# A change to a kernel

A Trainium2 kernel in raw Bass. Each change is traced through the code before it is run; then its result is given, and at the end why.

## The inputs

From the reference program:

~~~python
D_MODEL = 1024
BATCH = 1
SEQ = 256
DEPTH = 2
D_FF = 3 * D_MODEL
FFN_CONV = 3
N_BRANCH = 3
LRU_WIDTH = D_MODEL // 2
LRU_BLOCKS = 8
LRU_BLOCK_DIM = LRU_WIDTH // LRU_BLOCKS
LRU_CONV = 4
LRU_C = 8.0
DIFF_HEADS = 4
DIFF_HEAD_DIM = D_MODEL // 16
DIFF_WIDTH = DIFF_HEADS * 2 * DIFF_HEAD_DIM
ROT_DIM = DIFF_HEAD_DIM // 4
ROPE_THETA = 500000.0
Q_BLOCK = 128
RWKV_HEAD_DIM = 64
RWKV_WIDTH = D_MODEL // 2
RWKV_HEADS = RWKV_WIDTH // RWKV_HEAD_DIM
DECAY_LORA = 64
AAA_LORA = 64
GATE_LORA = 128
MV_LORA = 32
RWKV_COLS = 3 * RWKV_WIDTH + DECAY_LORA + AAA_LORA + GATE_LORA
NORM_EPS = 1e-6
SUBLN_EPS = 1e-5
GN_EPS = 64e-5
O_LX = N_BRANCH * D_MODEL
O_LY = O_LX + LRU_WIDTH
O_Q = O_LY + LRU_WIDTH
O_K = O_Q + DIFF_WIDTH
O_V = O_K + DIFF_WIDTH
O_RW = O_V + DIFF_WIDTH
IN_COLS = O_RW + RWKV_COLS
kernel_name = "hybrid_rglru_diffattn_rwkv7_adaln_block"
~~~

The reference program's inputs, by name, type and shape:

~~~text
x: float32 [1, 256, 1024]
c: float32 [1, 1024]
positions: int32 [1, 256]
w_mod: float32 [2, 1024, 6144]
b_mod: float32 [2, 6144]
norm1_g: float32 [2, 1024]
norm2_g: float32 [2, 1024]
final_g: float32 [1024]
w_in: float32 [2, 1024, 7424]
w_merge_a: float32 [2, 512, 1024]
w_merge_b: float32 [2, 512, 1024]
w_merge_c: float32 [2, 512, 1024]
w_out: float32 [2, 1024, 1024]
lru_conv_w: float32 [2, 4, 512]
lru_conv_b: float32 [2, 512]
lru_wa: float32 [2, 8, 64, 64]
lru_ba: float32 [2, 8, 64]
lru_wx: float32 [2, 8, 64, 64]
lru_bx: float32 [2, 8, 64]
lru_lambda: float32 [2, 512]
diff_lq1: float32 [2, 64]
diff_lk1: float32 [2, 64]
diff_lq2: float32 [2, 64]
diff_lk2: float32 [2, 64]
diff_subln_g: float32 [2, 128]
rwkv_mu: float32 [2, 1792]
rwkv_w0: float32 [2, 512]
rwkv_w2: float32 [2, 64, 512]
rwkv_a0: float32 [2, 512]
rwkv_a2: float32 [2, 64, 512]
rwkv_g2: float32 [2, 128, 512]
rwkv_kk: float32 [2, 512]
rwkv_ka: float32 [2, 512]
rwkv_rk: float32 [2, 8, 64]
rwkv_lnx_g: float32 [2, 512]
rwkv_lnx_b: float32 [2, 512]
rwkv_v0: float32 [1, 512]
rwkv_v1: float32 [1, 1024, 32]
rwkv_v2: float32 [1, 32, 512]
rwkv_vmu: float32 [1, 32]
ffn_up: float32 [2, 1024, 6144]
ffn_conv_w: float32 [2, 3, 6144]
ffn_conv_b: float32 [2, 6144]
ffn_down: float32 [2, 3072, 1024]
~~~

## The kernel

This version passes the check below. Parts that the changes do not touch are left out, as marked.

~~~python
import math
from contextlib import ExitStack
import numpy as np
import concourse.bass as bass
from concourse import mybir
ALU = mybir.AluOpType
ACT = mybir.ActivationFunctionType
F32 = mybir.dt.float32
F32R = mybir.dt.float32r
I32 = mybir.dt.int32
AX_X = mybir.AxisListType.X
P = 128
D = 1024
S = 256
L = 2
KT = D // P
W = 512
WT = W // P
FT = 3 * D // P
CH = 64
NCH = S // CH
RW, LR, AT, GA, OU, UP, DN, PAIRS = 0, 7, 11, 17, 35, 39, 63, 75
# ... lines 23 to 27 left out
_NAMES = [("n1g", 8), ("n2g", 8), ("bmod", 48), ("mu", 14), ("w0", 4), ("a0", 4), ("v0", 4), ("ba", 4), ("bx", 4),
          ("kk", 4), ("ka", 4), ("rk", 4), ("lng", 4), ("lnb", 4), ("vmu", 1), ("sub", 1), ("cw", 16), ("cb", 4),
          ("lam", 4), ("fw", 144), ("fb", 48), ("fg", 8), ("cc", 8)]
COL, NP = {}, 0
for _n, _w in _NAMES:
    COL[_n] = NP
# ... lines 34 to 80 left out
def _emptied():
    count, out = [0] * 4, []
    for g in range(L * PAIRS):
# ... lines 84 to 88 left out
EMPTIED = _emptied()
# ... lines 90 to 118 left out
            other = 10 - other
    return steps
STEPS = solve_steps()
NSTEP = len(STEPS)
SOLVED = [int(n) for n in np.cumsum([1 if k in ("ak", "n", "nt") else 2 for k, _, _, _ in STEPS])]
def step_no(kind, par, v):
    return next(i for i, s in enumerate(STEPS) if s[:3] == (kind, par, v))
def trunk_kernel(nc, wmain, wmod, small, v1v2, params, consts, lqk, x_t, positions, y_t):
    ctx = ExitStack()
    with ctx:
        def sb(name, shape, dt=F32):
            return ctx.enter_context(nc.sbuf_tensor(name, shape, dt))
        def sem(name):
            return ctx.enter_context(nc.semaphore(name))
        X = sb("X", [P, KT, S])
        H = sb("H", [P, KT, S])
        at_h = nc.sbuf_base - KT * S * 4
        at_ring = nc.sbuf_base
        ring = sb("ring", [P, SLOTS, PAIR])
        mring = sb("mring", [P, 2, D])
# ... lines 139 to 145 stand in the diff
        SIN = sb("SIN", [P, S])
        at_g = nc.sbuf_base
        G = sb("G", [P, FT, S])
        at_r = nc.sbuf_base
        R = sb("R", [P, 24, S])
        at_k = nc.sbuf_base + WT * S * 4
        ZS = sb("ZS", [P, 12, S])
        at_ab = nc.sbuf_base
        AB = sb("AB", [P, WT, S])
        at_kk = nc.sbuf_base
        KK = sb("KK", [P, WT, S])
        GG = sb("GG", [P, WT, S])
        BON = sb("BON", [P, WT, S])
        E = sb("E", [P, WT, S])
        WY = sb("WY", [P, 2, W])
        at_y = nc.sbuf_base
        YA = sb("YA", [P, WT, S])
        YB = sb("YB", [P, WT, S])
        at_tk = nc.sbuf_base
        TK = sb("TK", [P, 16, S])
# ... lines 166 to 176 left out
        WC = sb("WC", [P, 2, D], F32R)
# ... lines 178 to 180 left out
        HG1 = sb("HG1", [P, 4, S], F32R)
# ... lines 182 to 187 left out
        RT = sb("RT", [P, S])
        CM = sb("CM", [P, NCOMP, CH])
        mod = sb("mod", [P, 12, KT])
        Acol = sb("Acol", [P, KT])
        ones = sb("ones", [P, P])
        sm = sb("sm", [P, 92])
# ... lines 194 to 197 left out
        ps = ctx.enter_context(nc.psum_tensor("ps", [P, 8, 512], F32))
        V_, K_, R_ = ZS[:, 0:4, :], ZS[:, 4:8, :], ZS[:, 8:12, :]
        LD, CUM = G[:, 14:18, :], G[:, 18:22, :]
        V1 = G[:, 22, :].rearrange("p (k m) -> p k m", k=KT)
# ... lines 202 to 223 left out
        def first_blocks(g):
            buf, i = ((G, g), (R, g - 3), (TK, g - 6))[(g >= 3) + (g >= 6)]
# ... lines 226 to 228 left out
        def col(l, name, i=0, n=1):
            return PR[:, l, COL[name] + i:COL[name] + i + n]
# ... lines 231 to 254 left out
        def gate_cols(r, t, half):
            return G[:, 8 * r + 4 * t + 2 * half:8 * r + 4 * t + 2 * half + 2, :].rearrange("p a b -> p (a b)")
# ... lines 257 to 268 left out
        def duo(b):
            return ps[:, b, :].rearrange("p (t s) -> p t s", t=2)
# ... lines 271 to 276 left out
        pair_done = sem("pair_done")
        bank_free = [sem(f"bank_free{i}") for i in range(4)]
# ... lines 279 to 284 left out
        step = sem("dve_step")
        astep = sem("act_step")
        lora_z, lora_t, lora_mm, lora_act = sem("lora_shifted"), sem("lora_activated"), sem("lora_products"), sem("lora_read")
        zv_up, zv_ready, vf_moved, v_ready = sem("value_lora_up"), sem("value_lora_shifted"), sem("v_first_moved"), sem("v_ready")
# ... lines 289 to 303 left out
        tk_mm, tk_ev = sem("operands_turned"), sem("operands_by_position")
        t_mm, t_ev, t_init, w1_mm, w1_ev = (sem("solve_products"), sem("solve_read"), sem("solve_begun"),
                                            sem("akv_summed"), sem("akv_ready"))
        zy_mm, zy_ev, rb_mm, rb_ev = sem("zy_summed"), sem("zy_ready"), sem("read_products"), sem("read_ready")
        gm_ready = sem("state_factors_ready")
        u_mm, u_ready, s_mm, st_ready, o_mm, o_ev = (sem("u_summed"), sem("u_ready"), sem("state_summed"),
                                                     sem("state_ready"), sem("out_summed"), sem("out_ready"))
        gn_mm, gn_c, gn_sq, gn_rt, yc_ready = (sem("norm_summed"), sem("centred"), sem("centred_squared"),
                                               sem("norm_rooted"), sem("yc_ready"))
        oh_ready, ol_ready, mh_ready, ml_ready = (sem("out_weights_high"), sem("out_weights_low"), sem("merged_high"),
                                                  sem("merged_low"))
        i_ready, s_masks = sem("identities_ready"), sem("masks_landed")
        hg_ready, hgl_ready = sem("gate_input_high_ready"), sem("gate_input_low_ready")
        wh_ready, wl_ready, chunk_done = sem("chunk_high_ready"), sem("chunk_low_ready"), sem("chunk_high_used")
        pool_low = sem("chunk_low_by_pool")
        yh_ready, yl_ready = sem("branch_high_ready"), sem("branch_low_ready")
        mt_mm = sem("merged_turned")
        ph_ready, pl_ready, p_half = sem("half_pair_high_ready"), sem("half_pair_low_ready"), sem("first_half_pair_done")
        kk_max = sem("kk_sum_bounded")
        ol_pool = sem("out_weights_low_by_pool")
# ... lines 324 to 329 stand in the diff
        gn_inv = sem("norm_inverse_root")
        mg_ready, merged = sem("two_branches_merged"), sem("merged_ready")
        cv_step = sem("first_taps_done")
        u_begun, cv_done, gl_done, g_ready = sem("conv_begun"), sem("conv_done"), sem("gelu_done"), sem("hidden_split")
        hi_ready, lo_ready, half_done = sem("weights_high_ready"), sem("weights_low_ready"), sem("half_pair_done")
        hh_ready, hl_ready, g_prod, gh_ready = (sem("input_high_ready"), sem("input_low_ready"), sem("hidden_multiplied"),
                                                sem("hidden_high_ready"))
        n_step, n_astep = [0], [0]
        def tick(n):
            n[0] += 1
            return 1
        block = ctx.enter_context(nc.Block())
        @block.sync
        def _(sp):
            sp.dma_start(PR[:, :, :], params).then_inc(s_pr, 16)
            sp.dma_start(X[:, :, :], x_t).then_inc(s_x, 16)
            for g in range(8):
                sp.dma_start(first_blocks(g), wmod[2 * g:2 * g + 2].rearrange("n p d -> p n d")).then_inc(s_first[g], 16)
                if g in (3, 5, 7):
                    sp.dma_start(ring[:, g // 2 - 1, :], wmain[g // 2 - 1]).then_inc(s_w[g // 2 - 1], 16)
# ... lines 350 to 353 left out
            def pair(g):
                if g >= PAIRS and g < PAIRS + SLOTS:
                    sp.wait_ge(lo_ready, 2 * (g - UP - SLOTS + 1))
                elif g >= SLOTS:
                    sp.wait_ge(pair_done, g - SLOTS + 1)
# ... lines 359 to 361 left out
            for l in range(L):
# ... lines 363 to 383 left out
                if l:
                    sp.wait_ge(pair_done, PAIRS * l)
# ... lines 386 to 399 left out
        def _(pool):
# ... lines 401 to 421 left out
            for l in range(L):
# ... lines 423 to 428 left out
                for n in range(4):
# ... lines 430 to 432 left out
                    pool.wait_ge(bank_free[b], EMPTIED[g][b] + 1)
# ... lines 434 to 452 left out
        def _(act):
# ... lines 454 to 456 left out
            A(sm[:, CSIL:CSIL + 8], PR[:, 0, COL["cc"]:COL["cc"] + 8], ACT.Tanh, scale=0.5).then_inc(pre_act, 1)
            def squares(n, a=0, b=KT):
# ... lines 459 to 462 left out
                for m in range(a, b):
                    if n and m % 2 == 0:
                        act.wait_ge(x_tile, 4 * (n - 1) + m // 2 + 1)
                    elif n:
                        g = PAIRS * ((n - 1) // 2) + (OU if n % 2 else PAIRS - 4) + m // 2
                        at = banks_of(g)[0]
                        act.wait_ge(bank_free[at], EMPTIED[g][at] + 1)
# ... lines 470 to 472 left out
                act.wait_ge(x_ss, n + 1)
                A(RT[:, :], ps[:, 4, 0:S], ACT.Ln, bias=sm[:, EPS6:EPS6 + 1], scale=1.0 / D).then_inc(astep, tick(n_astep))
                act.wait_ge(astep, n_astep[0])
                A(RT[:, :], RT[:, :], ACT.Exp, scale=-0.5).then_inc(x_rt, 1)
            def shifts(n, u):
                for m in range(KT):
                    act.wait_ge(h_pre, 8 * n + m + 1)
                    if m == 0:
                        act.wait_ge(mod_ready, u + 1)
                    if n % 2:
                        if m == 0:
                            act.wait_ge(pair_done, PAIRS * (n // 2) + OU)
                        A(HH[:, m, :], H[:, m, :], ACT.Identity, bias=mod[:, u, m:m + 1]).then_inc(hh_ready, 1)
                    else:
                        if n == 0 and m < KT - 1:
                            act.wait_ge(h_used, m + 1)
                        elif n == 0:
                            act.wait_ge(pair_done, 2)
                        A(H[:, m, :], H[:, m, :], ACT.Identity, bias=mod[:, u, m:m + 1]).then_inc(h_ready, 1)
            def evac(l, k, out, func=ACT.Identity, scale=1.0):
# ... lines 493 to 498 stand in the diff
                if l == 0:
                    act.wait_ge(pair_done, 2)
                    act.wait_ge(cw_ready, 1)
                    for k in range(2):
                        for m in range(2):
                            i = A(G[:, 2 * k + m, :], duo(k)[:, m, :], ACT.Identity, bias=sm[:, CSH + 2 * k + m:CSH + 2 * k + m + 1])
                        i.then_inc(bank_free[k], 1)
                for k in range(0 if l else 2, 3):
                    evac(l, k, G[:, 2 * k:2 * k + 2, :])
                act.wait_ge(lora_z, 2 * l + 2)
                A(YA[0:64, 0, :], YA[0:64, 0, :], ACT.Tanh).then_inc(lora_t, 1)
# ... lines 510 to 516 stand in the diff
                    A(sm[:, 40:48], sm[:, 40:48], ACT.Exp, scale=-1.0).then_inc(pre_act, 1)
                    act.wait_ge(pre_act, 3)
                    A(sm[:, 48:56], sm[:, 40:48], ACT.Ln, bias=sm[:, ONE1:ONE1 + 1]).then_inc(pre_act, 1)
                    act.wait_ge(pre_dve, 5)
                    A(SIN[:, :], RT[:, :], ACT.Sin).then_inc(pre_act, 1)
                    A(COS[:, :], YB[:, 1, :], ACT.Sin).then_inc(pre_act, 1)
                base = 10 * l
                for i, (dst, h) in enumerate(((LD, 0), (AB, 4))):
                    act.wait_ge(lora_mm, 3 * l + i + 1)
# ... lines 526 to 533 stand in the diff
                act.wait_ge(h_ready, 8 * (l + 1))
                A(HG0[:, :, :], H[:, 0:4, :], ACT.Copy).then_inc(hg_ready, 1)
                A(HG1[:, :, :], H[:, 4:8, :], ACT.Copy).then_inc(hg_ready, 1)
                def half_pairs_high(a, b):
                    for y in range(a, b):
                        k, m = LR + y // 2, y % 2
                        g = PAIRS * l + k
                        if m == 0:
                            act.wait_ge(s_w[g % 4], 16 * (g // 4 + 1))
                        if y >= 4 and m == 0:
                            act.wait_ge(p_half, (GA - LR) * l + k - 2 - LR + 1)
                        elif y >= 4:
# ... lines 546 to 552 stand in the diff
                    act.wait_ge(zv_up, 3)
                    for j in range(4):
                        A(E[:, j, :], duo(6 + j // 2)[:, j % 2, :], ACT.Tanh, scale=0.5,
                          bias=PH[:, l, 8 + j:9 + j]).then_inc(zv_up, 1)
                evac(l, LR, ZX[:, 0:2, :])
                half_pairs_high(4, 6)
                act.wait_ge(kk_raw, 4 * l + 4)
                if l:
                    act.wait_ge(v_ready, 2)
                A(E[:, :, :], KK[:, :, :], ACT.Square).then_inc(kk_sq, 1)
                evac(l, LR + 1, ZX[:, 2:4, :])
                half_pairs_high(6, 8)
                for b in range(2):
                    act.wait_ge(kk_max, 2 * l + b + 1)
                    A(E[:, 2 * b:2 * b + 2, :], E[:, 2 * b:2 * b + 2, :], ACT.Ln).then_inc(astep, tick(n_astep))
                for b in range(2):
                    act.wait_ge(astep, n_astep[0] - 1 + b)
                    A(E[:, 2 * b:2 * b + 2, :], E[:, 2 * b:2 * b + 2, :], ACT.Exp, scale=-0.5).then_inc(kk_rt, 1)
                for k in (LR + 2, LR + 3):
                    evac(l, k, YA[:, 2 * (k - LR) - 4:2 * (k - LR) - 2, :], ACT.Gelu_apprx_tanh)
                    half_pairs_high(2 * (k - LR) + 4, 2 * (k - LR) + 6)
                def weights_high(x):
# ... lines 575 to 582 left out
                    A(chunk_high(x), chunk_of(ring, l, x), ACT.Copy).then_inc(wh_ready, 1)
                def gate_out(u):
                    _, n, k, _ = UNITS[u]
                    g, r, half = PAIRS * l + k, min(n // 2, 1), n % 2
                    act.wait_ge(pair_done, g + 2)
                    if n >= 4:
                        act.wait_ge(mg_ready, 4 * l + 2 * half + 2)
                    for t, b in enumerate(unit_banks(u)):
                        out = gate_cols(r, t, half)
                        if g % 4 < 3:
                            i = A(out, ps[:, b, :], ACT.Tanh, scale=0.5)
                        else:
                            A(out[:, S:2 * S], ps[:, b, 0:S], ACT.Tanh, scale=0.5)
                            i = A(out[:, 0:S], ps[:, b, S:2 * S], ACT.Tanh, scale=0.5)
                        i.then_inc(bank_free[b], 1)
# ... lines 598 to 604 left out
                A(LRI, CUM, ACT.Exp, scale=-1.0).then_inc(exps, 1)
                act.wait_ge(cm_ready, l + 1)
                A(LRA, LRA, ACT.Exp).then_inc(exps, 1)
                for k in range(AT, AT + 6):
# ... lines 609 to 611 left out
                    act.wait_ge(pair_done, g + 1)
                    A(R[:, 2 * (k - AT):2 * (k - AT) + 2, :], duo(g % 4), ACT.Identity).then_inc(bank_free[g % 4], 1)
# ... lines 614 to 618 left out
                for i in range(2):
                    for j in range(4):
                        act.wait_ge(lr_mm, 4 * l + 2 * i + j // 2 + 1)
                        A((LRA if i == 0 else LRI)[:, j, :], duo((4 if i == 0 else 6) + j // 2)[:, j % 2, :], ACT.Tanh, scale=0.5,
                          bias=PH[:, l, 12 + 4 * i + j:13 + 4 * i + j]).then_inc(lr_act, 1)
                act.wait_ge(qk_ready, 4 * (l + 1))
                for t in range(2):
                    act.wait_ge(avt_mm, 2 * l + t + 1)
                    A(AVT[:, t, :], ps[:, 4 + t, :], ACT.Copy).then_inc(avt_ev, 1)
# ... lines 628 to 633 left out
                A(LRA, LRA, ACT.Sqrt, scale=-1.0).then_inc(lq_rt, 1)
                act_chunks(6, 8)
                for tt in range(2):
# ... lines 637 to 639 left out
                    for c in range(2):
                        for h in range(4):
                            A(sc[:, c, h, :], sc[:, c, h, :], ACT.Exp, scale=0.125, bias=sm[:, MX + 4 * c + h:MX + 4 * c + h + 1],
                              accum_out=sm[:, ls + 4 * c + h:ls + 4 * c + h + 1]).then_inc(p_exp, 1)
                    if tt == 0:
# ... lines 645 to 648 left out
                        A(YH[:, :, :], YA[:, :, :], ACT.Copy).then_inc(yh_ready, 1)
# ... lines 650 to 652 left out
                for n, (kt, qt) in enumerate(((0, 0), (0, 1), (1, 1))):
                    act.wait_ge(pt_mm, 3 * l + n + 1)
                    A(PT[:, kt, :, qt * P:(qt + 1) * P], quad(4 + n), ACT.Copy).then_inc(pt_ev, 1)
                gate_out(2)
                act_chunks(14, 16)
                for n, b in enumerate((7, 4)):
                    act.wait_ge(ao_mm, 2 * l + n + 1)
                    A(E[:, 2 * n:2 * n + 2, :], duo(b), ACT.Square).then_inc(ao_sq, 1)
                for n in range(2):
                    act.wait_ge(as_mm, 2 * l + n + 1)
                    A(E[:, 2 * n:2 * n + 2, :], duo(5 + n), ACT.Ln, scale=1.0 / P, bias=sm[:, EPS5:EPS5 + 1]).then_inc(astep, tick(n_astep))
                for n in range(2):
                    act.wait_ge(astep, n_astep[0] - 1 + n)
                    A(E[:, 2 * n:2 * n + 2, :], E[:, 2 * n:2 * n + 2, :], ACT.Exp, scale=-0.5).then_inc(as_rt, 1)
                act.wait_ge(s_masks, 64)
                A(TTm.rearrange("p g m s -> p (g m) s"), over(small_mask(M_ID), 16), ACT.Copy).then_inc(i_ready, 1)
                A(Tm.rearrange("p g m s -> p (g m) s"), over(small_mask(M_ID), 16), ACT.Copy).then_inc(i_ready, 1)
                act_chunks(16, 17)
                for n in range(8):
# ... lines 672 to 675 left out
                    A(tok(n // 2)[:, n % 2, :], ps[:, 4 + n % 4, :], ACT.Copy).then_inc(tk_ev, 1)
                act_chunks(17, 18)
                for tt in range(2):
                    act.wait_ge(w1_mm, 4 * l + 2 * tt + 2)
                    A(WY[:, tt, :], ps[:, 6 + tt, :], ACT.Copy).then_inc(w1_ev, 1)
                act.wait_ge(yb_ready, 2 * (l + 1))
                act.wait_ge(chunk_done, NCHUNK * l + 16)
                A(YH[:, :, :], YB[:, :, :], ACT.Copy).then_inc(yh_ready, 1)
# ... lines 684 to 686 left out
                for j in range(4):
                    A(BON[:, j, :], BON[:, j, :], ACT.Identity, bias=col(l, "lnb", j)).then_inc(bon_biased, 1)
                act_chunks(22, 27)
                for c in range(2):
                    act.wait_ge(zy_mm, 6 * l + 2)
                    A(by_chunk(KK, c), ps[:, 4 + c, :].rearrange("p (t j s) -> p t j s", t=2, s=CH), ACT.Copy).then_inc(zy_ev, 1)
                for tt in range(2):
                    act.wait_ge(zy_mm, 6 * l + 4 + 2 * tt)
                    A(WY[:, tt, :], ps[:, 6 + tt, :], ACT.Copy).then_inc(zy_ev, 1)
                act_chunks(27, 30)
                act.wait_ge(bon_gated, 2 * (l + 1))
                for j in range(4):
                    A(GG[:, j, :], GG[:, j, :], ACT.Copy, scale=col(l, "lng", j)).then_inc(gg_ready, 1)
                for c in range(2):
                    act.wait_ge(o_mm, 4 * (l + 1))
                    A(by_chunk(AB, c), ps[:, 6 + c, :].rearrange("p (t j s) -> p t j s", t=2, s=CH), ACT.Copy).then_inc(o_ev, 1)
# ... lines 703 to 706 left out
                for b in range(2):
                    act.wait_ge(gn_mm, 4 * l + 3 + b)
                    A(E[:, 2 * b:2 * b + 2, :], duo(6 + b), ACT.Ln, scale=1.0 / 64, bias=sm[:, EPSG:EPSG + 1]).then_inc(gn_rt, 1)
                for b in range(2):
                    act.wait_ge(gn_rt, 2 * l + 1 + b)
                    A(E[:, 2 * b:2 * b + 2, :], E[:, 2 * b:2 * b + 2, :], ACT.Exp, scale=-0.5).then_inc(gn_inv, 1)
                act_chunks(32, 33)
                for b in range(2):
                    act.wait_ge(yc_ready, 2 * l + b + 1)
                    A(YCH[:, 2 * b:2 * b + 2, :], AB[:, 2 * b:2 * b + 2, :], ACT.Copy).then_inc(yh_ready, 1)
# ... lines 717 to 720 left out
                def out_high(j):
                    g = PAIRS * l + OU + j
                    act.wait_ge(s_w[g % 4], 16 * (g // 4 + 1))
                    A(OWH[j], ring[:, g % 4, :], ACT.Copy).then_inc(oh_ready, 1)
                def merged_high(k):
                    act.wait_ge(mt_mm, 4 * l + k + 1)
                    A(MH[:, 2 * k:2 * k + 2, :], duo(4 + k), ACT.Copy).then_inc(mh_ready, 1)
# ... lines 728 to 736 left out
                def high(i, n, early=False):
                    b = (g0 + n) % 4
                    act.wait_ge(s_w[b], i * 16 + 16 * ((g0 + n) // 4 + 1))
                    for h in range(2):
                        part = slice(h * D, h * D + D)
                        if early:
                            act.wait_ge(pair_done, PAIRS * l + OU)
                        elif h == 0:
                            act.wait_ge(half_done, i * 4 + (MLP * l + n - 1))
                        else:
                            act.wait_ge(pair_done, i * 4 + (g0 + n - 1))
                        A(WH[:, n % 2, part], ring[:, b, part], ACT.Copy).then_inc(hi_ready, 1)
# ... lines 749 to 754 left out
                def begin(i, q, first=False):
                    b = (g0 + q) % 4
                    act.wait_ge(pair_done, i * 4 + (g0 + q + 1))
                    if not (first and q < 2):
                        act.wait_ge(g_prod, i * 4 + (FT * l + q - 1))
                    for t in range(2):
                        j = i * 4 + (q + FT * t)
                        A(UB[:, q % 2, t, :], duo(b)[:, t, :], ACT.Identity, scale=PR[:, l, bass.ds(j + (COL["fw"] + 96), 1)],
                          bias=PR[:, l, bass.ds(j + COL["fb"], 1)]).then_inc(u_begun, 1)
# ... lines 764 to 766 left out
                def hidden_high(i, q):
                    act.wait_ge(g_prod, i * 4 + (FT * l + q + 1))
                    A(GH[:, bass.ds(i * 4 + q, 1), :], TP[:, q % 2:q % 2 + 1, :], ACT.Copy).then_inc(gh_ready, 1)
# ... lines 770 to 780 left out
                        act_tile(i, q)
                gelu(0, FT - 1)
                hidden_high(0, FT - 2)
                hidden_high(0, FT - 1)
                with act.Fori(FT // 4, MLP // 4 - 1) as i:
                    for q in range(4):
                        high(i, q + 2)
                high(0, MLP - 2)
                high(0, MLP - 1)
            squares(4)
        @block.vector
        def _(dve):
            V = nc.vector
            def after():
                dve.wait_ge(step, n_step[0])
            dve.wait_ge(s_pr, 16)
            dve.wait_ge(bd_zero, 6)
            dve.wait_ge(pre_act, 1)
            V.scalar_tensor_tensor(sm[:, CSIL:CSIL + 8], sm[:, CSIL:CSIL + 8], 1.0, PR[:, 0, COL["cc"]:COL["cc"] + 8],
                                   ALU.add, ALU.mult).then_inc(step, tick(n_step))
            after()
# ... lines 802 to 808 stand in the diff
                V.tensor_tensor(E[:, 2, :].rearrange("p (n d) -> p n d", n=4), lq[:, :, 0, :], lq[:, :, 1, :], ALU.mult).then_inc(step, tick(n_step))
                after()
                V.reduce_sum(sm[:, 24:28], E[:, 2, :].rearrange("p (n d) -> p n d", n=4), AX_X).then_inc(pre_dve, 1)
                for n in range(L):
                    lam = col(n, "lam", 0, 4)
                    V.scalar_tensor_tensor(sm[:, 40 + 4 * n:44 + 4 * n], lam, -1.0, lam, ALU.mult, ALU.max).then_inc(pre_dve, 1)
                ang, k1, red = YB[:, 2, :], YB[:, 3, :], RT[:, :]
                V.tensor_copy(YB[:, 1, :], YB[:, 0, :].bitcast(I32)).then_inc(step, tick(n_step))
                after()
                V.tensor_scalar(ang, YB[:, 1, :], C[:, FREQ:FREQ + 1], None, ALU.mult).then_inc(step, tick(n_step))
                for n, out in enumerate((red, YB[:, 1, :])):
                    after()
                    V.tensor_scalar(k1, ang, 1.0 / SQ2PI, 0.25 * n, ALU.mult, ALU.add).then_inc(step, tick(n_step))
                    after()
                    V.tensor_scalar(k1, k1, MAGIC, None, ALU.add).then_inc(step, tick(n_step))
                    after()
                    V.tensor_scalar(k1, k1, -MAGIC, None, ALU.add).then_inc(step, tick(n_step))
                    after()
                    V.scalar_tensor_tensor(out, k1, -C1, ang, ALU.mult, ALU.add).then_inc(step, tick(n_step))
                    after()
                    V.scalar_tensor_tensor(out, k1, -C2, out, ALU.mult, ALU.add).then_inc(step, tick(n_step))
# ... lines 830 to 836 left out
                for n in range(L):
                    lam = col(n, "lam", 0, 4)
# ... lines 839 to 843 left out
                    V.tensor_scalar(sm[:, SUBG + n:SUBG + n + 1], col(n, "sub"), 1.0 - lambda_init(n), None, ALU.mult).then_inc(step, tick(n_step))
# ... lines 845 to 869 left out
            def mod_vector(u):
                dve.wait_ge(mod_mm, u + 1)
                lay = 0 if u < 6 else 1
                V.tensor_tensor(mod[:, u, :], ps[:, 6 if u == 1 else 7, 0:8], col(lay, "bmod", 8 * mod_part(u), 8), ALU.add).then_inc(mod_ready, 1)
# ... lines 874 to 877 left out
            beside = [FIRST]
            def mod_beside(n):
                for _ in range(n):
                    mod_block(beside[0])
                    beside[0] += 1
            def norm_gain(gain, u):
                dve.wait_ge(mod_ready, u + 1)
                V.scalar_tensor_tensor(Acol[:, :], mod[:, u, :], 1.0, gain, ALU.add, ALU.mult).then_inc(step, tick(n_step))
            def norm(n, A_):
                after()
                dve.wait_ge(x_rt, n + 1)
                for m in range(KT):
                    V.scalar_tensor_tensor(H[:, m, :], X[:, m, :], A_[:, m:m + 1], RT[:, :], ALU.mult, ALU.mult).then_inc(h_pre, 1)
            def shift(src, dst, n, l, mu, out=None):
                V.tensor_tensor(dst[:, :, 1:S], src[:, :, 0:S - 1], src[:, :, 1:S], ALU.subtract).then_inc(step, tick(n_step))
                V.tensor_scalar(dst[:, :, 0:1], src[:, :, 0:1], -1.0, None, ALU.mult).then_inc(step, tick(n_step))
                after()
                for j in range(n):
                    i = V.scalar_tensor_tensor(dst[:, j, :], dst[:, j, :], col(l, "mu", mu + j), src[:, j, :], ALU.mult, ALU.add)
                    if out is None:
# ... lines 898 to 903 stand in the diff
                if l:
                    mod_vector(7)
                norm(2 * l, Acol)
                if l == 0:
                    for n in range(8, FIRST):
                        mod_block(n)
                    mod_vector(1)
                    dve.wait_ge(mod_ready, 2)
                    two = ring[:, 0:2, :].rearrange("p s f -> p (s f)").rearrange("p (q k o) -> p q k o", q=4, k=KT)
                    for k in range(KT):
                        if k == 0:
                            for g in range(2):
                                dve.wait_ge(s_w[g], 16)
                            V.tensor_scalar(CWA, two[:, :, k, :], mod[:, 1, k:k + 1], None, ALU.mult).then_inc(cw_acc, 1)
                        else:
                            dve.wait_ge(cw_acc, k)
                            V.scalar_tensor_tensor(CWA, two[:, :, k, :], mod[:, 1, k:k + 1], CWA, ALU.mult, ALU.add).then_inc(cw_acc, 1)
                    dve.wait_ge(cw_mm, 1)
                    V.tensor_copy(sm[:, CSH:CSH + 4], ps[:, 5, 0:4]).then_inc(cw_ready, 1)
                dve.wait_ge(bank_free[(PAIRS * l) % 4], EMPTIED[PAIRS * l][(PAIRS * l) % 4] + 1)
                shift(G[:, 0:2, :], YA[:, 0:2, :], 2, l, 0, lora_z)
                mod_beside(2)
                if l == 0:
                    derived()
                for k in (1, 2):
                    g = PAIRS * l + k
                    dve.wait_ge(bank_free[g % 4], EMPTIED[g][g % 4] + 1)
                shift(G[:, 2:6, :], K_, 4, l, 2)
                after()
                for j in range(4):
                    V.tensor_scalar(KK[:, j, :], K_[:, j, :], col(l, "kk", j), None, ALU.mult).then_inc(kk_raw, 1)
                if l:
                    V.tensor_copy(VF, V_).then_inc(vf_moved, 1)
                mod_beside(2)
                dve.wait_ge(lora_act, 10 * l + 8)
                V.tensor_scalar(AB[:, :, :], AB[:, :, :], 0.5, 0.5, ALU.mult, ALU.add).then_inc(step, tick(n_step))
                V.tensor_scalar(LD, LD, -0.5 * EM05, -0.5 * EM05, ALU.mult, ALU.add).then_inc(step, tick(n_step))
                after()
# ... lines 942 to 950 stand in the diff
                mids = sm[:, MIDS:MIDS + 16]
                V.tensor_copy(mids, cum4[:, :, CH // 2 - 1]).then_inc(step, tick(n_step))
                after()
                V.tensor_tensor(cum4, cum4, along(mids, CH), ALU.subtract).then_inc(step, tick(n_step))
                after()
                V.tensor_tensor(sm[:, GF:GF + 12].rearrange("p (j c) -> p j c", c=3),
                                cum4.rearrange("p (j c) t -> p j c t", c=NCH)[:, :, 0:3, CH - 1],
                                mids.rearrange("p (j c) -> p j c", c=NCH)[:, :, 1:4], ALU.add).then_inc(cc_ready, 1)
                for j in range(4):
                    V.tensor_scalar(BON[:, j, :], AB[:, j, :], -1.0, col(l, "ka", j), ALU.add, ALU.mult).then_inc(step, tick(n_step))
                after()
                V.scalar_tensor_tensor(K_, BON[:, :, :], 1.0, K_, ALU.add, ALU.mult).then_inc(step, tick(n_step))
                after()
                mod_beside(2)
                def half_pairs_low(a, b):
                    for y in range(a, b):
                        s = (PAIRS * l + LR + y // 2) % 4
                        part = slice(y % 2 * D, y % 2 * D + D)
                        dve.wait_ge(ph_ready, 2 * (GA - LR) * l + y + 1)
                        V.tensor_tensor(RLO[:, s, part], ring[:, s, part], half_high(y).bitcast(F32), ALU.subtract).then_inc(pl_ready, 1)
                half_pairs_low(0, 2)
                dve.wait_ge(pair_done, PAIRS * l + LR)
                if l:
                    dve.wait_ge(zv_up, 1)
                for i, high in enumerate((HG0, HG1)):
                    dve.wait_ge(hg_ready, 2 * l + i + 1)
                    V.tensor_tensor(HGL[:, 4 * i:4 * i + 4, :], H[:, 4 * i:4 * i + 4, :], high[:, :, :].bitcast(F32),
                                    ALU.subtract).then_inc(hgl_ready, 1)
                half_pairs_low(2, 4)
                mod_vector(6 * l + 2)
                if l:
                    dve.wait_ge(zv_up, 2)
                    zv = RT[0:32, :]
                    V.tensor_tensor(YB[0:32, 2, 1:S], zv[:, 0:S - 1], zv[:, 1:S], ALU.subtract).then_inc(step, tick(n_step))
                    V.tensor_scalar(YB[0:32, 2, 0:1], zv[:, 0:1], -1.0, None, ALU.mult).then_inc(step, tick(n_step))
                    after()
# ... lines 987 to 997 stand in the diff
                if l:
                    V.tensor_tensor(VF, VF, V_, ALU.subtract).then_inc(step, tick(n_step))
                    dve.wait_ge(zv_up, 7)
                    V.tensor_scalar(E[:, :, :], E[:, :, :], 0.5, 0.5, ALU.mult, ALU.add).then_inc(step, tick(n_step))
                    after()
                    V.tensor_tensor(E[:, :, :], E[:, :, :], VF, ALU.mult).then_inc(v_ready, 1)
                    dve.wait_ge(v_ready, 1)
                    V.tensor_tensor(V_, V_, E[:, :, :], ALU.add).then_inc(v_ready, 1)
                half_pairs_low(4, 6)
                mod_beside(2)
                half_pairs_low(6, 7)
                dve.wait_ge(kk_mm, l + 1)
                for b in range(2):
                    V.tensor_scalar(E[:, 2 * b:2 * b + 2, :], duo(4 + b), 1e-24, None, ALU.max).then_inc(kk_max, 1)
                half_pairs_low(7, 8)
                dve.wait_ge(kk_rt, 2 * (l + 1))
                V.tensor_tensor(KK[:, :, :], KK[:, :, :], E[:, :, :], ALU.mult).then_inc(kk_used, 1)
                V.tensor_tensor(LRA, CUM, LD, ALU.subtract).then_inc(cm_ready, 1)
                dve.wait_ge(kk_used, l + 1)
                V.tensor_tensor(AB[:, :, :], AB[:, :, :], KK[:, :, :], ALU.mult).then_inc(step, tick(n_step))
# ... lines 1018 to 1021 left out
                for b in range(2):
                    V.tensor_tensor(BON[:, 2 * b:2 * b + 2, :], duo(6 + b), V_[:, 2 * b:2 * b + 2, :], ALU.mult).then_inc(bon_ready, 1)
                half_pairs_low(10, 12)
                dve.wait_ge(exps, 4 * l + 2)
                V.tensor_tensor(R_, R_, E[:, :, :], ALU.mult).then_inc(feat, 1)
# ... lines 1027 to 1033 left out
                for k in (LR, LR + 1):
                    g = PAIRS * l + k
                    dve.wait_ge(bank_free[g % 4], EMPTIED[g][g % 4] + 1)
                for j in range(4):
                    V.tensor_scalar(XC[:, j, :], ZX[:, j, :], col(l, "cw", 12 + j), col(l, "cb", j), ALU.mult, ALU.add).then_inc(step, tick(n_step))
                for d in (1, 2, 3):
# ... lines 1040 to 1042 left out
                    for j in range(4):
                        i = V.scalar_tensor_tensor(XC[:, j, d:S], ZX[:, j, 0:S - d], col(l, "cw", 4 * (3 - d) + j), XC[:, j, d:S],
# ... lines 1045 to 1054 left out
                def gated(p):
# ... lines 1056 to 1059 left out
                    dve.wait_ge(pair_done, g + 1)
                    for b in unit_banks(v):
                        dve.wait_ge(bank_free[b], EMPTIED[gv][b] + 1)
                    for t, b in enumerate(unit_banks(u)):
                        gate = gate_cols(min(p // 2, 1), t, half)
                        V.scalar_tensor_tensor(gate, gate, 1.0, ps[:, b, :], ALU.add, ALU.mult).then_inc(bank_free[b], 1)
                    if p >= 4:
                        for t, b in enumerate(unit_banks(u)):
                            acc = gate_cols(0, t, half)
                            dve.wait_ge(mg_ready, 4 * l + 2 * half + t + 1)
                            dve.wait_ge(bank_free[b], EMPTIED[g][b] + 1)
# ... lines 1071 to 1077 left out
                for b in range(4):
                    g = PAIRS * l + AT + b
                    dve.wait_ge(bank_free[g % 4], EMPTIED[g][g % 4] + 1)
# ... lines 1081 to 1085 left out
                    V.tensor_tensor(tmp, duo(4 + b), over(SIN[:, :], 2), ALU.mult).then_inc(rope_mul, 1)
# ... lines 1087 to 1099 left out
                def read_scores(tt):
                    sc = S0 if tt == 0 else S1
                    for n, (t, c, h0, nh) in enumerate(SCORES):
# ... lines 1103 to 1110 left out
                        else:
                            V.tensor_tensor(sc[:, c, h0:h0 + 2, :], duo(b), over(C[:, NEG0:NEG0 + 2 * P], 2), ALU.add).then_inc(sc_read, 1)
# ... lines 1113 to 1153 left out
                for k in (LR + 2, LR + 3):
                    g = PAIRS * l + k
                    dve.wait_ge(bank_free[g % 4], EMPTIED[g][g % 4] + 1)
# ... lines 1157 to 1168 left out
                for n, b in enumerate((7, 4)):
                    dve.wait_ge(as_rt, 2 * l + n + 1)
                    e = E[:, 2 * n:2 * n + 2, :]
                    V.scalar_tensor_tensor(YB[:, 2 * n:2 * n + 2, :], duo(b), sm[:, SUBG + l:SUBG + l + 1], e,
# ... lines 1173 to 1217 left out
                for n in range(4):
                    dst = (RKm if n < 2 else RBm)[:, n % 2]
                    dve.wait_ge(rb_mm, 4 * l + n + 1)
                    V.tensor_tensor(dst, oct(4 + n), over(small_mask(M_UPI), 8), ALU.mult).then_inc(rb_ev, 1)
# ... lines 1222 to 1237 left out
                for b in range(2):
                    dve.wait_ge(gn_mm, 4 * l + 1 + b)
                    o = AB[:, 2 * b:2 * b + 2, :]
                    V.scalar_tensor_tensor(o, duo(4 + b), -1.0 / 64, o, ALU.mult, ALU.add).then_inc(gn_c, 1)
# ... lines 1242 to 1262 left out
                def merged_low(k):
                    dve.wait_ge(mh_ready, 4 * l + k + 1)
                    V.tensor_tensor(ML[:, 2 * k:2 * k + 2, :], duo(4 + k), MH[:, 2 * k:2 * k + 2, :].bitcast(F32),
# ... lines 1266 to 1279 left out
                def residual(g, j, scale):
                    for i in range(2):
                        m = 2 * j + i
                        if m < 6 or m == 7:
                            dve.wait_ge(pair_done, g + 1)
# ... lines 1285 to 1288 left out
                        V.scalar_tensor_tensor(X[:, m, :], residual_ps(g, j, i), scale[:, m:m + 1], X[:, m, :],
                                               ALU.mult, ALU.add).then_inc((x_tile, bank_free[banks_of(g)[0]])[i], 1)
# ... lines 1291 to 1298 left out
                norm_gain(col(l, "n2g", 0, 8), 3 if l == 0 else 9)
# ... lines 1300 to 1310 left out
                def conv_read(i, q):
                    if q < 0:
                        return i + EMPTIED[g0 + q + 4][(g0 + q) % 4]
                    return i + (EMPTIED[g0 + q][(g0 + q) % 4] + 1)
                def taps(i, q):
                    b = (g0 + q) % 4
                    for d in (1, 2):
                        for t in range(2):
                            j = i * 4 + (q + FT * t)
                            dve.wait_ge(u_begun if d == 1 else cv_step, i * 8 + (2 * (FT * l + q) + (2 if d == 1 else 1 + t)))
                            ins = V.scalar_tensor_tensor(UB[:, q % 2, t, d:S], duo(b)[:, t, 0:S - d],
                                                         PR[:, l, bass.ds(j + (COL["fw"] + 48 * (2 - d)), 1)], UB[:, q % 2, t, d:S],
                                                         ALU.mult, ALU.add)
                            ins.then_inc(cv_step if d == 1 else (cv_done, bank_free[b])[t], 1)
                def product(i, q):
                    dve.wait_ge(gl_done, i * 4 + (FT * l + q + 1))
                    dve.wait_ge(bank_free[(g0 + q) % 4], conv_read(i, q))
# ... lines 1328 to 1358 left out
                if l == 0:
                    norm_gain(col(1, "n1g", 0, 8), 6)
# ... lines 1361 to 1365 left out
            norm(4, col(0, "fg", 0, 8))
        @block.tensor
        def _(pe):
# ... lines 1369 to 1396 left out
            def emptied(g, b):
                if EMPTIED[g][b]:
                    pe.wait_ge(bank_free[b], EMPTIED[g][b])
# ... lines 1400 to 1406 left out
            def product(l, k, rhs, tiles=None, used=None):
# ... lines 1408 to 1419 left out
                last.then_inc(pair_done, 1)
            def product_split(l, k):
# ... lines 1422 to 1424 left out
                for m in range(2):
# ... lines 1426 to 1436 left out
                    if k > LR:
                        last.then_inc((p_half, pair_done)[m], 1)
                if k > LR:
                    return
                for m in range(2):
# ... lines 1442 to 1445 left out
                    last.then_inc((p_half, pair_done)[m], 1)
            pe.wait_ge(bd_zero, 6)
            for l in range(L):
# ... lines 1449 to 1477 left out
                for i in range(2):
                    rows = slice(64 * i, 64 * i + 64)
                    for j in range(4):
                        last = MM(duo(4 + 2 * i + j // 2)[:, j % 2, :], SW[rows, WL + j * P:WL + (j + 1) * P], YA[rows, 0, :],
# ... lines 1482 to 1486 left out
                for j in range(4):
                    last = MM(duo(4 + j // 2)[:, j % 2, :], SW[:, WG + j * P:WG + (j + 1) * P], YA[:, 1, :], start=True, stop=True)
# ... lines 1489 to 1492 left out
                if l:
# ... lines 1494 to 1501 left out
                    for j in range(4):
                        last = MM(duo(6 + j // 2)[:, j % 2, :], V2[0:32, j * P:(j + 1) * P], YB[0:32, 2, :], start=True, stop=True)
# ... lines 1504 to 1523 left out
                for k in range(AT, GA):
                    product_split(l, k)
                    b = k - AT - 1
                    if 0 <= b < 4:
                        g = PAIRS * l + AT + b
                        pe.wait_ge(bank_free[g % 4], EMPTIED[g][g % 4] + 1)
# ... lines 1530 to 1534 left out
                for i in range(2):
                    for h in range(2):
                        pe.wait_ge(xc_ready, 4 * l + 2 * h + 2)
                        pe.wait_ge(rope_mul, 4 * l + 2 * i + h + 1)
                        for j in (2 * h, 2 * h + 1):
                            last = MM(duo((4 if i == 0 else 6) + h)[:, j % 2, :], SW[:, WA + W * i + j * P:WA + W * i + (j + 1) * P],
                                      XC[:, j, :], start=True, stop=True)
                        last.then_inc(lr_mm, 1)
                for t in range(2):
                    g = PAIRS * l + AT + 4 + t
                    pe.wait_ge(bank_free[g % 4], EMPTIED[g][g % 4] + 1)
# ... lines 1546 to 1552 left out
                def token_unit(u):
# ... lines 1554 to 1558 left out
                    for k in range(nk):
# ... lines 1560 to 1575 left out
                        for t, b in enumerate(unit_banks(u)):
# ... lines 1577 to 1584 left out
                            if (k, t) == (nk - 1, 1):
                                i.then_inc(pair_done, 2 if kind == "gate" else 1)
# ... lines 1587 to 1639 left out
                for n in range(8):
                    t = n % 2
                    src = (KK, AB, K_, V_)[n // 2]
# ... lines 1643 to 1723 left out
                chunk_products(4, K_, R_, rb_mm)
                pe.wait_ge(zy_ev, 4 * l + 4)
                chunk_products(6, AB, R_, rb_mm)
# ... lines 1727 to 1740 left out
                for c in range(NCH):
# ... lines 1742 to 1750 left out
                    if c:
# ... lines 1752 to 1755 left out
                        for j in range(4):
                            last = MM(ps[:, 6 + hf, (4 * tt + j) * 64:(4 * tt + j + 1) * 64], ST[:, j, :], R_[:, j, cols],
# ... lines 1758 to 1790 left out
                def out(j, a, b):
# ... lines 1792 to 1805 left out
                    if b == KT:
                        last.then_inc(pair_done, 1)
# ... lines 1808 to 1825 left out
                def up_first():
                    b = g0 % 4
                    pe.wait_ge(bank_free[b], EMPTIED[g0][b])
# ... lines 1829 to 1836 left out
                    for m in range(2):
# ... lines 1838 to 1842 left out
                        last.then_inc((half_done, pair_done)[m], 1)
                def up(i, q):
                    g = g0 + q
                    b = g % 4
                    pe.wait_ge(bank_free[b], i + EMPTIED[g][b])
                    for m in range(2):
# ... lines 1849 to 1851 left out
                        last.then_inc((half_done, pair_done)[m], 1)
# ... lines 1853 to 1858 left out
                def down(i, q, first=False):
# ... lines 1860 to 1863 left out
                    for m in range(2):
# ... lines 1865 to 1871 left out
                        last.then_inc((half_done, pair_done)[m], 1)
# ... lines 1873 to 1894 left out
def kernel(x, c, positions, w_mod, b_mod, norm1_g, norm2_g, final_g, w_in, w_merge_a, w_merge_b, w_merge_c, w_out,
# ... lines 1896 to 1909 left out
    for l in range(L):
# ... lines 1911 to 1928 left out
        mu = rwkv_mu[l]
        mu = np.concatenate([mu[3 * W:], mu[W:2 * W], mu[0:W], mu[2 * W:3 * W]])
        v0 = rwkv_v0[l - 1] if l else zero(W, np.float32)
        vmu = np.concatenate([rwkv_vmu[l - 1], zero(P - 32, np.float32)]) if l else zero(P, np.float32)
        parts = {"n1g": norm1_g[l], "n2g": norm2_g[l], "bmod": bm, "mu": mu, "w0": rwkv_w0[l], "a0": rwkv_a0[l], "v0": v0,
# ... lines 1934 to 1970 left out
~~~

## The check

Each version is built for the chip and then run in the instruction-level simulator with its race detector on. The run must end, and the outputs must be finite and agree with the reference within bounds. A version can fail by a data race, a semaphore race, a deadlock, NaN or inf, wrong values, a read of memory that it has not written, or a refusal by the build. The simulator fills memory that was never written with NaN and refuses most reads of bytes that still belong to an earlier tile.

## Change 1, to the kernel above

~~~diff
--- before.py
+++ after.py
@@ -139,7 +139,7 @@
         macc = sb("macc", [P, 2, D])
         C = sb("C", [P, NC_])
         PR = sb("PR", [P, L, NP])
-        PH = sb("PH", [P, L, 20])
+        PH = sb("PH", [P, L, 28])
         at_sw = nc.sbuf_base
         SW = sb("SW", [P, 2048])
         COS = sb("COS", [P, S])
@@ -324,6 +324,7 @@
         bon_biased, bon_gated = sem("bonus_biased"), sem("bonus_gated")
         gg_ready, gn_kk = sem("norm_gains_gated"), sem("centred_gated")
         c_ready = sem("c_activated")
+        ph_made, mix_own = sem("one_minus_mu"), sem("own_share_of_shift")
         h_used, cw_acc, cw_mm, cw_ready = (sem("h_used_without_shift"), sem("shift_products"), sem("shift_products_summed"),
                                            sem("shift_of_first_pairs"))
         x_tile, out_half = sem("residual_first_tile"), sem("out_first_tile")
@@ -493,6 +494,15 @@
                 g = PAIRS * l + k
                 act.wait_ge(pair_done, g + 1)
                 return A(out, duo(g % 4), func, scale=scale).then_inc(bank_free[g % 4], 1)
+            def own_share(l, k):
+                g = PAIRS * l + k
+                act.wait_ge(pair_done, g + 1)
+                act.wait_ge(ph_made, L)
+                dst, j0 = (R_, 2 * k - 6) if k < 5 else (V_, 2 * k - 10)
+                if l and k == 5:
+                    act.wait_ge(vf_moved, 1)
+                for m in range(2):
+                    A(dst[:, j0 + m, :], duo(g % 4)[:, m, :], ACT.Copy, scale=PH[:, l, 20 + 2 * k - 6 + m:21 + 2 * k - 6 + m]).then_inc(mix_own, 1)
             for l in range(L):
                 squares(2 * l)
                 shifts(2 * l, 1 if l == 0 else 7)
@@ -510,7 +520,7 @@
                 A(YA[:, 1, :], YA[:, 1, :], ACT.Tanh, scale=0.5).then_inc(lora_t, 1)
                 act.wait_ge(lora_t, 3 * l + 2)
                 A(YA[:, 1, :], YA[:, 1, :], ACT.Copy, scale=0.5, bias=0.5).then_inc(lora_t, 1)
-                evac(l, 3, G[:, 6:8, :])
+                own_share(l, 3)
                 if l == 0:
                     act.wait_ge(pre_dve, 3)
                     A(sm[:, 24:28], sm[:, 24:28], ACT.Exp).then_inc(pre_act, 1)
@@ -526,8 +536,8 @@
                     for j in range(4):
                         A(dst[:, j, :], duo(4 + 2 * i + j // 2)[:, j % 2, :], ACT.Tanh, scale=0.5,
                           bias=PH[:, l, h + j:h + j + 1]).then_inc(lora_act, 1)
-                evac(l, 4, G[:, 8:10, :])
-                evac(l, 5, G[:, 10:12, :])
+                own_share(l, 4)
+                own_share(l, 5)
                 act.wait_ge(lora_mm, 3 * l + 3)
                 for b in range(2):
                     A(GG[:, 2 * b:2 * b + 2, :], duo(4 + b), ACT.Copy).then_inc(lora_act, 1)
@@ -546,7 +556,7 @@
                             act.wait_ge(pair_done, g - 2 + 1)
                         A(half_high(y), ring[:, g % 4, m * D:m * D + D], ACT.Copy).then_inc(ph_ready, 1)
                 half_pairs_high(0, 4)
-                evac(l, 6, G[:, 12:14, :])
+                own_share(l, 6)
                 if l:
                     act.wait_ge(zv_up, 1)
                     A(RT[0:32, :], ps[0:32, 6, 0:S], ACT.Copy).then_inc(zv_up, 1)
@@ -802,7 +812,8 @@
             V.tensor_scalar(sm[:, CSIL:CSIL + 8], sm[:, CSIL:CSIL + 8], 0.5, None, ALU.mult).then_inc(c_ready, 1)
             dve.wait_ge(c_ready, 1)
             for n in range(L):
-                V.tensor_scalar(PH[:, n, :], PR[:, n, COL["w0"]:COL["w0"] + 20], 0.5, None, ALU.mult).then_inc(step, tick(n_step))
+                V.tensor_scalar(PH[:, n, 0:20], PR[:, n, COL["w0"]:COL["w0"] + 20], 0.5, None, ALU.mult).then_inc(step, tick(n_step))
+                V.tensor_scalar(PH[:, n, 20:28], PR[:, n, COL["mu"] + 6:COL["mu"] + 14], -1.0, 1.0, ALU.mult, ALU.add).then_inc(ph_made, 1)
             def derived():
                 dve.wait_ge(s_par, 64)
                 lq = E[:, 0:2, :].rearrange("p a b -> p (a b)").rearrange("p (n two d) -> p n two d", n=4, two=2)
@@ -898,6 +909,16 @@
                         i.then_inc(step, tick(n_step))
                     else:
                         i.then_inc(out, 1)
+            def neighbour_share(l, k):
+                g = PAIRS * l + k
+                dst, j0 = (R_, 2 * k - 6) if k < 5 else (V_, 2 * k - 10)
+                dve.wait_ge(mix_own, 8 * l + 2 * k - 4)
+                for m in range(2):
+                    i = V.scalar_tensor_tensor(dst[:, j0 + m, 1:S], duo(g % 4)[:, m, 0:S - 1], col(l, "mu", 2 * k + m), dst[:, j0 + m, 1:S],
+                                               ALU.mult, ALU.add)
+                    i.then_inc((step, bank_free[g % 4])[m], 1)
+                tick(n_step)
+                dve.wait_ge(bank_free[g % 4], EMPTIED[g][g % 4] + 1)
             for l in range(L):
                 if l == 0:
                     norm_gain(col(l, "n1g", 0, 8), 0)
@@ -942,9 +963,7 @@
                 for j in range(4):
                     V.tensor_tensor_scan(CUM[:, j, :], C[:, RESET:RESET + S], LD[:, j, :], 0.0, ALU.mult, ALU.add).then_inc(step, tick(n_step))
                 for k in (3, 4):
-                    g = PAIRS * l + k
-                    dve.wait_ge(bank_free[g % 4], EMPTIED[g][g % 4] + 1)
-                shift(G[:, 6:10, :], R_, 4, l, 6)
+                    neighbour_share(l, k)
                 mod_beside(2)
                 after()
                 cum4 = CUM.rearrange("p j (c t) -> p (j c) t", t=CH)
@@ -987,11 +1006,7 @@
                     V.scalar_tensor_tensor(YB[0:32, 2, :], YB[0:32, 2, :], PR[0:32, l, COL["vmu"]:COL["vmu"] + 1], zv,
                                            ALU.mult, ALU.add).then_inc(zv_ready, 1)
                 for k in (5, 6):
-                    g = PAIRS * l + k
-                    dve.wait_ge(bank_free[g % 4], EMPTIED[g][g % 4] + 1)
-                if l:
-                    dve.wait_ge(vf_moved, 1)
-                shift(G[:, 10:14, :], V_, 4, l, 10)
+                    neighbour_share(l, k)
                 after()
                 for j in range(4):
                     V.scalar_tensor_tensor(BON[:, j, :], R_[:, j, :], col(l, "rk", j), K_[:, j, :], ALU.mult, ALU.mult).then_inc(rk_ready, 1)
~~~

### Trace

1. Hunks in order.
- `PH` grows from `[P, L, 20]` to `[P, L, 28]`, 64 bytes more per partition. Every later `sb` allocation moves by 64 bytes.
- Two semaphores are new: `ph_made` and `mix_own`.
- ACT gets `own_share(l, k)`. It reads bank `g % 4` and writes a half of `R_` (k = 3, 4) or `V_` (k = 5, 6), two `mix_own` increments per call, none on `bank_free`.
- `evac` of pairs 3, 4, 5 and 6 into `G[:, 6:14, :]` becomes `own_share`, at the same places in ACT's stream.
- The DVE prologue writes `PH[:, n, 0:20]` as before and `PH[:, n, 20:28]` from the mu columns, with `ph_made`.
- DVE gets `neighbour_share(l, k)`: it reads the bank, adds into `dst[:, :, 1:S]`, and increments `step` and `bank_free`.
- Both `shift` calls onto `R_` and `V_` go, with their `bank_free` waits and the DVE wait on `vf_moved`.

2. Arithmetic. The old `shift` gave (prev − cur)·mu + cur, with −cur·mu + cur at column 0. The new form is cur·(1 − mu) on all S columns, plus mu·prev on 1:S. These agree, column 0 included.

3. Indices. `parts` packs mu as 14 columns, and `COL["mu"] + 6 : + 14` is the eight of mu 6..13.
- k=3: PH columns 20, 21; DVE `col(l, "mu", 2 * k + m)` gives 6, 7; j0 = 0 in `R_`.
- k=4: PH 22, 23; mu 8, 9; j0 = 2.
- k=5: PH 24, 25; mu 10, 11; j0 = 0 in `V_`.
- k=6: PH 26, 27; mu 12, 13; j0 = 2.

The old calls used mu 6 for `R_` and 10 for `V_`, four columns each. The sets match. `ALU.mult` by −1.0 then `ALU.add` 1.0 gives 1 − mu.

4. Does layer 0 need the `CSH` bias on these pairs? Only `for k in range(2)` adds it. Pair 2 already went through plain `evac`, as did 3..6, so no bias is lost.

5. Operands. ACT reads PSUM with `ACT.Copy` and a `[P,1]` scale, the form of `A(GG[:, j, :], GG[:, j, :], ACT.Copy, scale=col(...))`. The DVE instruction has one PSUM tensor input, one SBUF tensor and one SBUF pointer scalar; the Trainium skill's PSUM page allows at most one tensor input from PSUM. Output and second input are the same bytes, elementwise in place, as `taps` does with `UB`. Legal.

6. Is `PH[:, l, 20:28]` ready? DVE increments `ph_made` once per layer index, total 2, and ACT waits `ph_made, L` = 2 before the first read. Both increments are needed, so the wait has one meaning. Columns 0:20 keep their `step` tick.

7. ACT to DVE order on `mix_own`. Increments come only from ACT, two per call, eight per layer. DVE waits 8l + 2k − 4: for l=0, 2, 4, 6, 8; for l=1, 10, 12, 14, 16. Each is the count after the second half of that k, so both halves of `dst` are written and ACT has finished reading the bank. No ACT/DVE conflict on that bank × quadrant remains; ACT's next call reads the neighbouring bank.

8. Bank release to PE. l=0: pairs 3..6 sit in banks 3, 0, 1, 2. l=1: g = 78..81, banks 2, 3, 0, 1. Each pair still gives one `bank_free` increment, now from DVE's m=1 instruction, so the `EMPTIED` counts hold. The m=0 read carries `step` only: can PE overwrite early? The Trainium skill's TensorE page calls DVE's queue strict FIFO, so m=0's read precedes m=1's completion. `residual` and `taps` release a bank through the second instruction in the same way. Pair g+4's product is gated by `pe.wait_ge(bank_free[b], EMPTIED[g][b])`. An increment by another engine on that bank follows a product that already waited for this one, so no wait is met by the wrong increment.

9. Read-after-write inside DVE. `tick(n_step)` counts the m=0 increment; m=1 is awaited by the closing `dve.wait_ge(bank_free[g % 4], EMPTIED[g][g % 4] + 1)`. After k = 3, 4 an `after()` follows, and after k = 5, 6 another stands before the `rk` products. m=0 and m=1 write different rows. The `R_` and `V_` readers on DVE are covered.

10. Waits lost with the removed blocks. `shift` held an `after()` that could have covered the scans into `CUM`; the `after()` before `cum4` still does. `vf_moved` moved to ACT: `if l and k == 5: act.wait_ge(vf_moved, 1)`. It is incremented once, at l=1, after the copy of old `V_`; k=6 follows on the same queue. The subtraction `V.tensor_tensor(VF, VF, V_, ...)` comes after the second `after()`.

11. Earlier writes to `R_` than before. For l=1, own_share(3) waits `pair_done` 79, a product of layer 1's input. That input rests on `h_pre` from DVE's norm, which follows all layer-0 DVE work, and PE's own layer-0 reads of `R_` precede that product on its queue. In layer 0 no printed line touches `R_` or `V_` earlier. The alias definitions between lines 202 and 223 are left out, so a temporary living there cannot be excluded.

12. Deadlock? DVE's first `neighbour_share` follows `lora_act, 10 * l + 8`. On ACT those eight increments precede own_share(4), and own_share(3) precedes them. PE's pair 7 needs bank 3 of pair 3, now freed later, by DVE; for it DVE needs the LoRA products and nothing of pair 7. Before k = 5, 6 DVE waits `pair_done, PAIRS * l + LR` (pairs 0..6, whose reused banks are those of pairs 0..2, freed by ACT) and, for l=1, `zv_up` 2, which ACT gives just after own_share(6). own_share(5) needs `vf_moved`, which DVE gives before its lora_act wait. ACT's `evac(l, LR, ...)` needs pair 7, whose `pl_ready` 0..1 and `hgl_ready` come before `neighbour_share(5)` and whose bank is already free. ACT's wait `zv_up` 3 depends on `zv_ready`, also issued before `neighbour_share(5)`. No cycle appears.

13. Readers of `G[:, 6:14, :]` as copied pairs: the only printed ones were the removed shifts; later `gate_cols` are written by `gate_out` before use. The Pool loop's wait on `bank_free[b]` has its g hidden, but the count for any pair is unchanged.

14. Space grows by 64 bytes and two semaphores; the total cannot be formed from the printed lines.

15. The riskiest new access is DVE's read of a bank and `dst` that ACT has just used, closed by `dve.wait_ge(mix_own, 8 * l + 2 * k - 4)`. Its release to PE is closed by the m=1 increment and FIFO order. No fault follows from the printed lines; the forecast is a pass, with the hidden aliases as the residue.

Verdict before the run: it passes the check (chance of passing: 86 in 100).

### Result

The version passed the check. It also gave the right result on a Trainium2 chip.

## Why change 1 passed

A near version failed with a data race:

~~~text
PsumBankConflict: PSUM bank conflict (core 0): DVE READ(ps) and the earlier Activation READ(ps) both use PSUM bank 0, partitions 0-31, and nothing orders them: the earlier instruction is Activation instruction #44 and engine DVE is only synchronized with Activation instructions through #43.
Prior Instruction I-736 : ACT Activation out=[dt.float32@ZS_set+2816:[[3072, 128], [1, 256]]] in=[dt.float32@ps_set+256:[[4096, 128], [1, 256]], 0, dt.float32@PH_set+23:[[56, 128], [1, 1]], 0] func=ActivationFunctionType.Copy  update:S[own_share_of_shift]++1
[cut]
~~~

From that version to this one:

~~~diff
--- before.py
+++ after.py
@@ -913,6 +913,6 @@
                 g = PAIRS * l + k
                 dst, j0 = (R_, 2 * k - 6) if k < 5 else (V_, 2 * k - 10)
+                dve.wait_ge(mix_own, 8 * l + 2 * k - 4)
                 for m in range(2):
-                    dve.wait_ge(mix_own, 8 * l + 2 * k - 6 + m + 1)
                     i = V.scalar_tensor_tensor(dst[:, j0 + m, 1:S], duo(g % 4)[:, m, 0:S - 1], col(l, "mu", 2 * k + m), dst[:, j0 + m, 1:S],
                                                ALU.mult, ALU.add)
~~~

The easy place to break is the hand-over of one PSUM bank inside a pair. `own_share` has ACT read both halves of bank `g % 4`, and `neighbour_share` has DVE read the same bank.

The near version waited per half, `8 * l + 2 * k - 6 + m + 1`. For l=0, k=4, m=0 that is 3, the increment of ACT's first half only. The message names ACT's second half: `ps_set+256` is bank 0's second half, `PH_set+23` is 20 + 2 + 1, and `ZS_set+2816` is row 11, thus `R_[:, 3]`. The DVE side is likely the m=0 read; the message prints no operands for it. Different columns of the bank do not help.

Here `dve.wait_ge(mix_own, 8 * l + 2 * k - 4)` stands before the loop: 4 for k=4, after both halves. Pair 3 was safe even in the near version, because `own_share(l, 3)` precedes the eight activations behind `lora_act, 10 * l + 8`. Pair 4 follows them.

The rule comes from the message and the skill's PSUM page, which agree: two engines may not access one bank and quadrant at once, reads included. On release, `bank_free` rides on DVE's second read.

The trace in hindsight. The forecast was right. Step 7 decided it: waits of 2, 4, 6, 8 and 10, 12, 14, 16 each come after both halves, so ACT has left the bank. Step 8's gate on pair g+4 rested on left-out lines of `product_split`, since g+4 is pair 7 to 10 of the layer, step 11 on left-out aliases, and step 13 on Pool's hidden g; the passing run shows no fault there in the simulator, and the chip's right result agrees. Step 14's total was never formed, and the build accepted it.

To carry over. When two engines now read the same PSUM bank in turn, check that the second waits for the first engine's last read of the whole bank, not only for the half it needs itself.
